# Moving one feed-forward pair from the plain path to the seven-product path, with the weight ring's slot bookkeeping and the side-work schedule adjusted

A Trainium2 kernel in raw Bass, reviewed for correctness before it was run.

## The reference

~~~python
import jax, jax.numpy as jnp
from jax import lax
import numpy as np
D_MODEL = 1024
BATCH = 1
SEQ = 512
DEPTH = 1
CHUNK = 64
Q_BLOCK = 128
EPS = 1e-6
POOL_WIDTH = D_MODEL // 4
POOL_WINDOWS = (2, 4, 8, 16)
POOL_GROUPS = len(POOL_WINDOWS)
POOL_GROUP = POOL_WIDTH // POOL_GROUPS
GLA_WIDTH = D_MODEL // 4
GLA_HEADS = 4
GLA_HEAD_DIM = GLA_WIDTH // GLA_HEADS
GLA_GATE_RANK = 16
GLA_TAU = 16.0
FOX_WIDTH = D_MODEL - POOL_WIDTH - GLA_WIDTH
FOX_HEAD_DIM = 64
FOX_HEADS = FOX_WIDTH // FOX_HEAD_DIM
D_FF = ((-(-8 * D_MODEL // 3)) + 255) // 256 * 256
IN_SIZES = (POOL_WIDTH,
            GLA_WIDTH, GLA_WIDTH, GLA_WIDTH, GLA_WIDTH,
            GLA_GATE_RANK,
            FOX_WIDTH, FOX_WIDTH, FOX_WIDTH,
            FOX_HEADS)
IN_WIDTH = sum(IN_SIZES)
def _split_points():
    pts, acc = [], 0
    for s in IN_SIZES[:-1]:
        acc += s
        pts.append(acc)
    return pts
def rmsnorm(x, g):
    x32 = x.astype(jnp.float32)
    y = x32 * lax.rsqrt(jnp.mean(x32 * x32, axis=-1, keepdims=True) + EPS) * g.astype(jnp.float32)
    return y.astype(x.dtype)
def pool_mixer(u, w_pool, pool_scale):
    B, T, _ = u.shape
    u32 = u.astype(jnp.float32)
    cs = jnp.cumsum(u32, axis=1)
    cs_pad = jnp.concatenate([jnp.zeros((B, 1, POOL_WIDTH), jnp.float32), cs], axis=1)
    t1 = jnp.arange(1, T + 1)
    means = []
    for gi, w in enumerate(POOL_WINDOWS):
        lo, hi = gi * POOL_GROUP, (gi + 1) * POOL_GROUP
        lagged = jnp.concatenate([jnp.zeros((B, w - 1, POOL_GROUP), jnp.float32),
                                  cs_pad[:, :T - w + 1, lo:hi]], axis=1)
        cnt = jnp.minimum(t1, w).astype(jnp.float32)
        means.append((cs[:, :, lo:hi] - lagged) / cnt[None, :, None])
    d = (jnp.concatenate(means, axis=-1) - u32).astype(u.dtype)
    d = d.reshape(B, T, POOL_GROUPS, POOL_GROUP)
    y = jnp.einsum('btgc,gcd->btgd', d, w_pool).reshape(B, T, POOL_WIDTH)
    return y * pool_scale
def gla_mixer(q, k, v, g, a_low, w_a_up, b_a, gla_gn):
    B, T, _ = q.shape
    H, Dh, C = GLA_HEADS, GLA_HEAD_DIM, CHUNK
    NC = T // C
    def heads(z):
        return z.astype(jnp.float32).reshape(B, NC, C, H, Dh).transpose(0, 3, 1, 2, 4)
    log_a = jax.nn.log_sigmoid(jnp.einsum('btr,rd->btd', a_low.astype(jnp.float32),
                                          w_a_up.astype(jnp.float32)) + b_a.astype(jnp.float32)) / GLA_TAU
    qh = heads(q) * (Dh ** -0.5)
    kh, vh, la = heads(k), heads(v), heads(log_a)
    bcum = jnp.cumsum(la, axis=3)
    b_last = bcum[:, :, :, -1:, :]
    ref = bcum[:, :, :, C // 2 - 1:C // 2, :]
    q_in = qh * jnp.exp(bcum - ref)
    k_in = kh * jnp.exp(ref - bcum)
    causal = jnp.tril(jnp.ones((C, C), dtype=bool))
    att = jnp.where(causal, jnp.einsum('bhncd,bhnsd->bhncs', q_in, k_in), 0.0)
    o_intra = jnp.einsum('bhncs,bhnse->bhnce', att, vh)
    kv = jnp.einsum('bhncd,bhnce->bhnde', kh * jnp.exp(b_last - bcum), vh)
    dec = jnp.exp(b_last[:, :, :, 0, :])
    def step(S, inp):
        kv_n, dec_n = inp
        return dec_n[..., None] * S + kv_n, S
    S0 = jnp.zeros((B, H, Dh, Dh), jnp.float32)
    _, S_prev = lax.scan(step, S0, (kv.transpose(2, 0, 1, 3, 4), dec.transpose(2, 0, 1, 3)))
    S_prev = S_prev.transpose(1, 2, 0, 3, 4)
    o_inter = jnp.einsum('bhncd,bhnde->bhnce', qh * jnp.exp(bcum), S_prev)
    o = o_intra + o_inter
    o = o * lax.rsqrt(jnp.mean(o * o, axis=-1, keepdims=True) + EPS)
    o = o.transpose(0, 2, 3, 1, 4).reshape(B, T, GLA_WIDTH) * gla_gn.astype(jnp.float32)
    return (o * jax.nn.silu(g.astype(jnp.float32))).astype(q.dtype)
def fox_mixer(q, k, v, f_logit, b_f):
    B, T, _ = q.shape
    H, Dh = FOX_HEADS, FOX_HEAD_DIM
    nb = T // Q_BLOCK
    def heads(z):
        return z.astype(jnp.float32).reshape(B, T, H, Dh).transpose(0, 2, 1, 3)
    qh = heads(q) * (Dh ** -0.5)
    kh, vh = heads(k), heads(v)
    logf = jax.nn.log_sigmoid(f_logit.astype(jnp.float32) + b_f.astype(jnp.float32))
    F = jnp.cumsum(logf, axis=1).transpose(0, 2, 1)
    q_blocks = qh.reshape(B, H, nb, Q_BLOCK, Dh).transpose(2, 0, 1, 3, 4)
    F_blocks = F.reshape(B, H, nb, Q_BLOCK).transpose(2, 0, 1, 3)
    kpos = jnp.arange(T)
    def block(args):
        qb, Fb, i = args
        s = jnp.einsum('bhqd,bhkd->bhqk', qb, kh) + Fb[..., None] - F[:, :, None, :]
        qpos = i * Q_BLOCK + jnp.arange(Q_BLOCK)
        s = jnp.where(kpos[None, :] <= qpos[:, None], s, -jnp.inf)
        p = jax.nn.softmax(s, axis=-1)
        return jnp.einsum('bhqk,bhkd->bhqd', p, vh)
    o = lax.map(block, (q_blocks, F_blocks, jnp.arange(nb)))
    return o.transpose(1, 0, 3, 2, 4).reshape(B, T, FOX_WIDTH).astype(q.dtype)
def first_inputs(seed: int = 0) -> dict:
    key = jax.random.key(seed)
    ks = jax.random.split(key, 16)
    f32 = jnp.float32
    nrm = lambda k, shape: jax.random.normal(k, shape, f32)
    return {
        "x": nrm(ks[0], (BATCH, SEQ, D_MODEL)),
        "ln1": 1.0 + 0.02 * nrm(ks[1], (DEPTH, D_MODEL)),
        "w_in": nrm(ks[2], (DEPTH, D_MODEL, IN_WIDTH)) * D_MODEL ** -0.5,
        "w_pool": nrm(ks[3], (DEPTH, POOL_GROUPS, POOL_GROUP, POOL_GROUP)) * POOL_GROUP ** -0.5,
        "pool_scale": 0.5 + 0.1 * nrm(ks[4], (DEPTH, POOL_WIDTH)),
        "w_a_up": nrm(ks[5], (DEPTH, GLA_GATE_RANK, GLA_WIDTH)) * GLA_GATE_RANK ** -0.5,
        "b_a": 0.1 * nrm(ks[6], (DEPTH, GLA_WIDTH)),
        "gla_gn": 1.0 + 0.02 * nrm(ks[7], (DEPTH, GLA_WIDTH)),
        "b_f": 3.0 + 0.5 * nrm(ks[8], (DEPTH, FOX_HEADS)),
        "w_o": nrm(ks[9], (DEPTH, D_MODEL, D_MODEL)) * D_MODEL ** -0.5,
        "ln2": 1.0 + 0.02 * nrm(ks[10], (DEPTH, D_MODEL)),
        "w_gu": nrm(ks[11], (DEPTH, D_MODEL, 2 * D_FF)) * D_MODEL ** -0.5,
        "w_down": nrm(ks[12], (DEPTH, D_FF, D_MODEL)) * D_FF ** -0.5,
        "ln_f": 1.0 + 0.02 * nrm(ks[13], (D_MODEL,)),
    }
def first_block(x, ln1, w_in, w_pool, pool_scale, w_a_up, b_a, gla_gn, b_f, w_o, ln2, w_gu, w_down, ln_f):
    pts = _split_points()
    for l in range(DEPTH):
        h = rmsnorm(x, ln1[l])
        z = jnp.einsum('btd,de->bte', h, w_in[l])
        u_pool, gq, gk, gv, gg, ga, fq, fk, fv, ff = jnp.split(z, pts, axis=-1)
        y_pool = pool_mixer(u_pool, w_pool[l], pool_scale[l])
        y_gla = gla_mixer(gq, gk, gv, gg, ga, w_a_up[l], b_a[l], gla_gn[l])
        y_fox = fox_mixer(fq, fk, fv, ff, b_f[l])
        mix = jnp.concatenate([y_pool.astype(x.dtype), y_gla.astype(x.dtype), y_fox.astype(x.dtype)], axis=-1)
        x = x + jnp.einsum('btd,de->bte', mix, w_o[l])
        h = rmsnorm(x, ln2[l])
        gate, up = jnp.split(jnp.einsum('btd,df->btf', h, w_gu[l]), 2, axis=-1)
        x = x + jnp.einsum('btf,fd->btd', jax.nn.silu(gate) * up, w_down[l])
    return rmsnorm(x, ln_f)
MLA_HEADS = 8
MLA_NOPE = 64
MLA_ROPE = 32
MLA_V = 64
MLA_Q_RANK = 384
MLA_KV_RANK = 256
ROPE_BASE = 10000.0
MLA_WIDTH = MLA_HEADS * MLA_V
DSA_HEADS = 8
DSA_HEAD_DIM = 64
DSA_WIDTH = DSA_HEADS * DSA_HEAD_DIM
IDX_HEADS = 8
IDX_DIM = 32
TOPK_MAX = 256
REL_BUCKETS = 32
REL_MAX_DIST = 128
IN_SPLITS = (MLA_Q_RANK, MLA_KV_RANK, MLA_ROPE, MLA_WIDTH,
             DSA_WIDTH, DSA_WIDTH, DSA_WIDTH, DSA_WIDTH,
             IDX_HEADS * IDX_DIM, IDX_DIM, IDX_HEADS,
             D_MODEL, D_MODEL)
IN_TOTAL = sum(IN_SPLITS)
def rmsnorm_2(x, g):
    xf = x.astype(jnp.float32)
    y = xf * lax.rsqrt(jnp.mean(xf * xf, axis=-1, keepdims=True) + EPS)
    return (y * g.astype(jnp.float32)).astype(x.dtype)
def rope(x, pos):
    half = x.shape[-1] // 2
    freqs = ROPE_BASE ** (-jnp.arange(half, dtype=jnp.float32) / half)
    ang = pos.astype(jnp.float32)[:, None] * freqs[None, :]
    cos = jnp.cos(ang)[None, :, None, :].astype(x.dtype)
    sin = jnp.sin(ang)[None, :, None, :].astype(x.dtype)
    x1, x2 = x[..., :half], x[..., half:]
    return jnp.concatenate([x1 * cos - x2 * sin, x1 * sin + x2 * cos], axis=-1)
def t5_bucket(rel):
    nb = REL_BUCKETS // 2
    max_exact = nb // 2
    ret = (rel > 0).astype(jnp.int32) * nb
    n = jnp.abs(rel)
    nf = jnp.maximum(n, 1).astype(jnp.float32)
    large = max_exact + (jnp.log(nf / max_exact) / np.log(REL_MAX_DIST / max_exact)
                         * (nb - max_exact)).astype(jnp.int32)
    large = jnp.minimum(large, nb - 1)
    return ret + jnp.where(n < max_exact, n, large)
def to_blocks(a):
    return jnp.moveaxis(a.reshape((a.shape[0], -1, Q_BLOCK) + a.shape[2:]), 1, 0)
def from_blocks(a):
    a = jnp.moveaxis(a, 0, 1)
    return a.reshape((a.shape[0], -1) + a.shape[3:])
def mla_attention(q_nope, q_pe, k_nope, k_pe, v, pos):
    scale = (MLA_NOPE + MLA_ROPE) ** -0.5
    key_chunk = pos // CHUNK
    def block(args):
        qn, qp, qpos = args
        logits = (jnp.einsum('bqhd,bkhd->bhqk', qn, k_nope)
                  + jnp.einsum('bqhr,bkr->bhqk', qp, k_pe))
        logits = logits.astype(jnp.float32) * scale
        mask = key_chunk[None, :] <= (qpos // CHUNK)[:, None]
        logits = jnp.where(mask[None, None], logits, -jnp.inf)
        p = jax.nn.softmax(logits, axis=-1).astype(v.dtype)
        return jnp.einsum('bhqk,bkhd->bqhd', p, v)
    out = lax.map(block, (to_blocks(q_nope), to_blocks(q_pe), pos.reshape(-1, Q_BLOCK)))
    return from_blocks(out)
def dsa_attention(q, k, v, q_idx, k_idx, w_idx, rel_bias, pos, topk):
    scale = DSA_HEAD_DIM ** -0.5
    key_chunk = pos // CHUNK
    gather = jax.vmap(lambda src, ids: src[ids])
    def block(args):
        qb, qi, wi, qpos = args
        qchunk = qpos // CHUNK
        s = jnp.einsum('bqhd,bkd->bqhk', qi, k_idx).astype(jnp.float32) * (IDX_DIM ** -0.5)
        score = jnp.einsum('bqhk,bqh->bqk', jax.nn.relu(s),
                           wi.astype(jnp.float32) * (IDX_HEADS ** -0.5))
        admissible = key_chunk[None, :] <= qchunk[:, None]
        score = jnp.where(admissible[None], score, -jnp.inf)
        _, idx = lax.top_k(score, topk)
        valid = (idx // CHUNK) <= qchunk[None, :, None]
        k_sel = gather(k, idx)
        v_sel = gather(v, idx)
        logits = jnp.einsum('bqhd,bqkhd->bhqk', qb, k_sel).astype(jnp.float32) * scale
        bias = rel_bias[t5_bucket(idx - qpos[None, :, None])]
        logits = logits + jnp.transpose(bias, (0, 3, 1, 2)).astype(jnp.float32)
        logits = jnp.where(valid[:, None], logits, -jnp.inf)
        p = jax.nn.softmax(logits, axis=-1).astype(v.dtype)
        return jnp.einsum('bhqk,bqkhd->bqhd', p, v_sel)
    out = lax.map(block, (to_blocks(q), to_blocks(q_idx), to_blocks(w_idx),
                          pos.reshape(-1, Q_BLOCK)))
    return from_blocks(out)
def second_inputs(seed: int = 0) -> dict:
    key = jax.random.key(seed)
    ks = jax.random.split(key, 13)
    def dense(k, shape):
        return jax.random.normal(k, shape, jnp.float32) * shape[-2] ** -0.5
    def gain(k, shape):
        return 1.0 + 0.05 * jax.random.normal(k, shape, jnp.float32)
    return {
        'x': jax.random.normal(ks[0], (BATCH, SEQ, D_MODEL), jnp.float32),
        'norm_g': gain(ks[1], (DEPTH, D_MODEL)),
        'w_in': dense(ks[2], (DEPTH, D_MODEL, IN_TOTAL)),
        'g_q_lat': gain(ks[3], (DEPTH, MLA_Q_RANK)),
        'w_uq': dense(ks[4], (DEPTH, MLA_Q_RANK, MLA_HEADS * (MLA_NOPE + MLA_ROPE))),
        'g_kv_lat': gain(ks[5], (DEPTH, MLA_KV_RANK)),
        'w_ukv': dense(ks[6], (DEPTH, MLA_KV_RANK, MLA_HEADS * (MLA_NOPE + MLA_V))),
        'w_o_a': dense(ks[7], (DEPTH, MLA_WIDTH, D_MODEL)),
        'w_o_b': dense(ks[8], (DEPTH, DSA_WIDTH, D_MODEL)),
        'w_out': dense(ks[9], (DEPTH, D_MODEL, D_MODEL)),
        'rel_bias': 0.5 * jax.random.normal(ks[10], (REL_BUCKETS, DSA_HEADS), jnp.float32),
        'final_g': gain(ks[11], (D_MODEL,)),
    }
def second_block(x, norm_g, w_in, g_q_lat, w_uq, g_kv_lat, w_ukv, w_o_a, w_o_b, w_out,
              rel_bias, final_g):
    B, S, _ = x.shape
    pos = jnp.arange(S, dtype=jnp.int32)
    topk = min(TOPK_MAX, S // 4)
    cuts = np.cumsum(IN_SPLITS)[:-1].tolist()
    for l in range(DEPTH):
        h = rmsnorm_2(x, norm_g[l])
        (q_lat, c_kv, k_rope, z_a, q_b, k_b, v_b, z_b,
         q_idx, k_idx, w_idx, gate_a, gate_b) = jnp.split(h @ w_in[l], cuts, axis=-1)
        q = (rmsnorm_2(q_lat, g_q_lat[l]) @ w_uq[l]).reshape(B, S, MLA_HEADS, MLA_NOPE + MLA_ROPE)
        q_nope, q_pe = q[..., :MLA_NOPE], rope(q[..., MLA_NOPE:], pos)
        kv = (rmsnorm_2(c_kv, g_kv_lat[l]) @ w_ukv[l]).reshape(B, S, MLA_HEADS, MLA_NOPE + MLA_V)
        k_nope, v_a = kv[..., :MLA_NOPE], kv[..., MLA_NOPE:]
        k_pe = rope(k_rope[:, :, None, :], pos)[:, :, 0, :]
        y_a = mla_attention(q_nope, q_pe, k_nope, k_pe, v_a, pos).reshape(B, S, MLA_WIDTH)
        y_a = y_a * jax.nn.silu(z_a)
        y_b = dsa_attention(q_b.reshape(B, S, DSA_HEADS, DSA_HEAD_DIM),
                            k_b.reshape(B, S, DSA_HEADS, DSA_HEAD_DIM),
                            v_b.reshape(B, S, DSA_HEADS, DSA_HEAD_DIM),
                            q_idx.reshape(B, S, IDX_HEADS, IDX_DIM), k_idx, w_idx,
                            rel_bias, pos, topk).reshape(B, S, DSA_WIDTH)
        y_b = y_b * jax.nn.silu(z_b)
        merged = (jax.nn.sigmoid(gate_a) * (y_a @ w_o_a[l])
                  + jax.nn.sigmoid(gate_b) * (y_b @ w_o_b[l]))
        x = x + merged @ w_out[l]
    return rmsnorm_2(x, final_g)
def setup_inputs(seed=0):
    out = dict(first_inputs(seed))
    for name, value in second_inputs(seed + 1).items():
        if name != "x":
            out[name + "_2"] = value
    return out
def reference(
    x, ln1, w_in, w_pool, pool_scale, w_a_up, b_a, gla_gn, b_f, w_o, ln2, w_gu, w_down, ln_f,
    norm_g_2, w_in_2, g_q_lat_2, w_uq_2, g_kv_lat_2, w_ukv_2, w_o_a_2, w_o_b_2, w_out_2,
    rel_bias_2, final_g_2,
):
    x = first_block(
        x, ln1, w_in, w_pool, pool_scale, w_a_up, b_a, gla_gn, b_f, w_o, ln2, w_gu, w_down,
        ln_f,
    )
    return second_block(
        x, norm_g_2, w_in_2, g_q_lat_2, w_uq_2, g_kv_lat_2, w_ukv_2, w_o_a_2, w_o_b_2, w_out_2,
        rel_bias_2, final_g_2,
    )
_drawn_inputs = setup_inputs
def setup_inputs(seed=0):
    import zlib
    import numpy as np
    out = dict(_drawn_inputs(seed))
    spreads = {}
    factors = {'ln1': 3.177,
     'b_a': 3.667,
     'gla_gn': 7.651,
     'ln2': 3.874,
     'norm_g_2': 4.293,
     'g_q_lat_2': 8.0,
     'g_kv_lat_2': 8.0}
    for name, (base, spread) in spreads.items():
        noise = np.random.default_rng([zlib.crc32(name.encode()), seed]).standard_normal(out[name].shape)
        drawn = base * np.exp(spread * noise) if base else spread * noise
        out[name] = __import__('jax').numpy.asarray(drawn.astype(out[name].dtype))
    for name, factor in factors.items():
        out[name] = (out[name] * factor).astype(out[name].dtype)
    return out
~~~

## The kernel before

This version passed the check below.

Parts that the change does not touch are left out, as marked.

~~~python
from contextlib import ExitStack
import numpy as np
import concourse.bass as bass
from concourse import mybir
from concourse.alu_op_type import AluOpType as ALU
F32 = mybir.dt.float32
F32R = mybir.dt.float32r
BF16 = mybir.dt.bfloat16
ACT = mybir.ActivationFunctionType
AX = mybir.AxisListType.X
D = 1024
T = 512
NK = D // 128
DFF = 2816
NPAIR = DFF // 128
OLD_PAIRS = 6
CHUNKS = (0, 6, 10, 16, 22)
WITH_UNIT = tuple(range(15))
LATE = 14
EPS = 1e-6
UT = 8
NTILES = 1296
BIG = 1.0e30
GONE = -3.0e38
REL = 640
NST, NW = 3, 4
RANKS = 3
LN_EXP = "natural_log_exp_and_others"
OFF = {1: 0, 2: 256, 3: 640}
O_POOL, O_GQ, O_GK, O_GV, O_GG, O_GA = 0, 256, 512, 768, 1024, 1280
O_FQ, O_FK, O_FV, O_FF = 1296, 1808, 2320, 2832
P_QL, P_CKV, P_KR, P_ZA = 0, 384, 640, 672
P_QB, P_KB, P_VB, P_ZB = 1184, 1696, 2208, 2720
P_QI, P_KI, P_WI, P_GA, P_GB = 3232, 3488, 3520, 3528, 4552
VEC = {}
_at = 0
for _name, _n in (("ln1", 8), ("ln2", 8), ("ln_f", 8), ("norm_g_2", 8), ("final_g_2", 8),
                  ("pool_scale", 2), ("b_a", 2), ("gla_gn", 2), ("g_q_lat_2", 3),
                  ("g_kv_lat_2", 2), ("b_f", 1)):
    VEC[_name] = (_at, _n)
    _at += _n
NVEC = _at
class Signal:
    def __init__(self, sem, by=1):
        self.sem, self.by, self.n, self.total, self.value = sem, by, 0, 0, {}
    def tick(self, *names):
        self.n += self.by
        for name in names:
            self.value[name] = self.n
        return self.sem, self.by
    def __call__(self, name=None):
        return self, name
    def start_over(self):
        self.total, self.n = self.n, 0
class Queue:
    def __init__(self, e, counting=False):
        self.e, self.counting, self.passed = e, counting, {}
    def wait_ge(self, *points):
        if self.counting:
            return
        need = {}
        for point in points:
            if point is None:
# ... lines 64 to 77 left out
class Ring:
# ... lines 79 to 82 left out
    def take(self):
        i = self.n % len(self.bufs)
        self.n += 1
        free = self.free[i]
        assert free != "taken", "a buffer is taken before it was released"
        self.free[i] = "taken"
        return i, self.bufs[i], free
# ... lines 90 to 111 left out
def cols(c0, n=128):
    return tuple(range(c0, c0 + n))
def f32(ap):
    return ap.bitcast(F32)
# ... lines 116 to 120 left out
def build(nc, wall, xT, vecs, wa, wp, relb, cf, cph, coh, cb, scratch, outT):
    plan = []
    ctx = ExitStack()
    with ctx:
        KB = 1024
# ... lines 126 to 133 left out
        X = fixed("X", [128, NK, T])
        HH = fixed("HH", [128, NK, T], F32R)
        HL = fixed("HL", [128, NK, T], F32R)
        WS = fixed("WS", [128, NST, UT * 128])
        WH = fixed("WH", [128, NW, UT * 128], F32R)
        WL = fixed("WL", [128, NW, UT * 128], F32R)
        ident = fixed("ident", [128, 128])
        RT_at = place["at"]
        RT = fixed("RT", [128, T])
# ... lines 143 to 147 left out
        V = fixed("V", [128, NVEC])
# ... lines 149 to 153 left out
        SS = at("SS", [128, 6, 512], F32, place["at"])
# ... lines 155 to 172 left out
        R = (place["at"] + 511) // 512 * 512
# ... lines 174 to 176 left out
        MH = sub("MH", [128, 8, T], F32R, 0)
        ML = sub("ML", [128, 8, T], F32R, 16)
# ... lines 179 to 201 left out
        F = sub("F", [128, T], F32, 22)
# ... lines 203 to 206 left out
        PT = sub("PT", [128, 2560], F32, 84)
# ... lines 208 to 214 left out
        NB = ("A11", "A12", "A22", "s1", "s2", "s3", "s4")
        NH = {n: [sub(f"n_{n}{hl}", [128, 4, 256], F32R, 8 * i + 4 * hl) for hl in range(2)] for i, n in enumerate(NB)}
        NF_at = {n: (8 * i + 4) * 256 for i, n in enumerate(NB)} | {"A21": 90 * 256}
        NF = sub("NF", [128, 94 * 256], F32, 0)
        GA = sub("GA", [128, 6, 2, T], F32R, 70)
# ... lines 220 to 234 left out
        LQH = sub("LQH", [128, 3, T], F32R, 16)
        LQL = sub("LQL", [128, 3, T], F32R, 22)
        LKH = sub("LKH", [128, 2, T], F32R, 28)
        LKL = sub("LKL", [128, 2, T], F32R, 32)
# ... lines 239 to 246 left out
        YAH = sub("YAH", [128, 4, T], F32R, 36)
        YAL = sub("YAL", [128, 4, T], F32R, 44)
# ... lines 249 to 252 left out
        YBH = sub("YBH", [128, 4, T], F32R, 52)
        YBL = sub("YBL", [128, 4, T], F32R, 60)
# ... lines 255 to 257 left out
        RQ = sub("RQ", [128, T], F32, 42)
        RK = sub("RK", [128, T], F32, 50)
        oh = sub("oh", [32, REL], F32, 36)
        brow = sub("brow", [8, REL], F32, 39)
        MGH = sub("MGH", [128, 8, T], F32R, 0)
        MGL = sub("MGL", [128, 8, T], F32R, 16)
        rows = nc.dram_tensor("rows", (8, REL), F32, kind="Internal").ap()
        bank = [ctx.enter_context(nc.psum_tensor(f"bank{i}", [128, 512], F32)) for i in range(8)]
        signals = []
        def signal(name, by=1):
            signals.append(Signal(ctx.enter_context(nc.semaphore(name)), by))
# ... lines 269 to 284 left out
        dense, sums = signal("dense"), signal("sums")
        norm_a, norm_v = signal("norm_a"), signal("norm_v")
        out_v, out_a = signal("out_v"), signal("out_a")
        tanh, silu = signal("tanh"), signal("silu")
        forget_p, forget_a, forget_v = signal("forget_p"), signal("forget_a"), signal("forget_v")
        stack_a, stack_v = signal("stack_a"), signal("stack_v")
        bstack_a, bstack_v = signal("bstack_a"), signal("bstack_v")
        bstack_in = [signal(f"bstack_in{i}", 16) for i in range(3)]
        gla_p, gla_a, gla_v = signal("gla_p"), signal("gla_a"), signal("gla_v")
        pool_p, pool_a, pool_v, pool_g = signal("pool_p"), signal("pool_a"), signal("pool_v"), signal("pool_g")
        logits, turned, mixed = signal("logits"), signal("turned"), signal("mixed")
        row_max, neg_max, exps, moved = signal("row_max"), signal("neg_max"), signal("exps"), signal("moved")
        inverse, share_v, share_a = signal("inverse"), signal("share_v"), signal("share_a")
        gated_v = signal("gated_v")
        gate_up, gate_up_g, merge = signal("gate_up"), signal("gate_up_g"), signal("merge")
        norm2_v, norm2_a = signal("norm2_v"), signal("norm2_a")
        w_neg, w_low_d = signal("w_neg"), [signal(f"w_low_d{i}", 16) for i in range(NW)]
        block_add = signal("block_add")
        block_hi, block_low = signal("block_hi"), signal("block_low")
        block_in, block_sum = [signal(f"block_in{i}", 16) for i in range(6)], [signal(f"block_sum{i}", 16) for i in range(4)]
        product_end, partial, corner = signal("product_end"), signal("partial"), signal("corner")
        istack_a, istack_v = signal("istack_a"), signal("istack_v")
        idx_p, idx_a, idx_v, topk = signal("idx_p"), signal("idx_a"), signal("idx_v"), signal("topk")
        masked = signal("masked")
        rope, row_p, row_a = signal("rope"), signal("row_p"), signal("row_a")
        last_a, last_v, last_g = signal("last_a"), signal("last_v"), signal("last_g")
        def vec(name, c):
            return V[:, VEC[name][0] + c:VEC[name][0] + c + 1]
        steps = []
        known = set()
        NU = NTILES // UT
        unit_low, unit_end, unit_at = {}, {}, {}
        slots = {"next": 0, "user": [None] * (2 * NW)}
        NUP = NU - 2 * (NPAIR - OLD_PAIRS)
        block_at, managed, line_up = {}, set(), []
        count = {"tile": 0, "split": 0, "unit": 0}
        now = {"low": w_low_v, "due": 0.0, "per": 0.0, "product": None, "ahead": NST, "look": 2}
        first, behind = [], []
        d_ring, s_ring, t_ring, y_ring = Ring(bank[0:2]), Ring(bank[2:4]), Ring(bank[4:6]), Ring(bank[6:8])
        sq_ring, tmp_ring = Ring(sqb), Ring(tmpb)
        def do(kind, **kw):
            steps.append((kind, kw))
        def slot(n, user):
            at_s = slots["next"] % (2 * NW)
            slots["next"] += n
            before = slots["user"][at_s:at_s + n]
            slots["user"][at_s:at_s + n] = [user] * n
            return at_s, before
        def split():
            u = count["split"]
            if u < NUP:
                count["split"] += 1
                unit_low[u] = now["low"] if now["low"] != "dma" else w_low_d[u % NW]
                line_until(("unit", u))
                do("split", u=u, ahead=now["ahead"], before=before_of[u])
        before_of = {}
        def line_until(item):
            if item[0] == "unit" and item[1] not in managed:
                unit_at[item[1]], before_of[item[1]] = slot(2, item)
                return
            while item not in block_at and (item[0] != "unit" or item[1] not in unit_at):
                got = line_up.pop(0)
                if got[0] == "unit":
                    unit_at[got[1]], before_of[got[1]] = slot(2, got)
                else:
                    block_at[got] = slot(1, ("block", got))
        def tile(what):
            t = count["tile"]
            count["tile"] += 1
            plan.append(what)
            while count["split"] <= min(t // UT + now["look"], NUP - 1) and count["split"] not in managed:
                split()
            return t
        def step_behind():
            for work in (first, behind):
                while work:
                    got = next(work[0], "end")
                    if got == "end":
                        work.pop(0)
                    elif got == "not yet":
                        break
                    else:
                        return
        def go_behind():
            now["due"] = now["due"] + now["per"] if first or behind else 0.0
            while now["due"] >= 1 and (first or behind):
                now["due"] -= 1
                step_behind()
        HALVES = {"h1": (HH, HL), "h2": (HH, HL), "h3": (HH, HL), "mix": (MH, ML), "lk": (LKH, LKL), "lq": (LQH, LQL),
                  "ya": (YAH, YAL), "yb": (YBH, YBL), "mg": (MGH, MGL)}
        def half_of(x, k):
            if x[:2] == "gu":
# ... lines 377 to 385 left out
        def product(name, mat, k0, column, x, n, out, x0=0, ring=None):
            ring = ring or d_ring
            i, b, free = ring.take()
            part = []
            for k in range(n):
                while (x, x0 + k) not in known:
                    yield "not yet"
                part.append((tile((mat, k0 + k, column)), k))
                if k % 2 == 1 or k == n - 1:
                    do("mm", name=name, tiles=part, n=n, x=x, x0=x0, b=b, free=free)
                    part = []
# ... lines 397 to 588 left out
        def attention(pairs, p_ring, pt_ring):
# ... lines 590 to 625 left out
            for ready, begin in pairs:
# ... lines 627 to 629 left out
                for hl in range(2):
                    for i in range(4):
# ... lines 632 to 654 left out
                        yield
            while to_share or to_b or to_c or to_d:
                if to_d:
                    step_d()
# ... lines 659 to 820 left out
        def make(g, name):
            line_until((g, name))
            do("w_block", g=g, name=name, before=block_at[g, name][1])
            follower = {"B22": "T1", "T2": "T3"}.get(name)
            if follower:
# ... lines 826 to 831 left out
        def group_at(g, period, at):
            if not OLD_PAIRS <= g < NPAIR:
                return
            o = open_of.setdefault(g, {})
# ... lines 836 to 853 left out
            elif x == (0, 0):
                do("partial", g=g, name="p", b=o["y"], dst=c_p)
                if g > OLD_PAIRS:
                    make(g, "T2")
            elif x == (0, 1):
# ... lines 859 to 889 left out
                do("seven_mult", g=g)
            elif x == ((2, 0) if g == LATE else (1, 7)):
                do("seven_hi", g=g)
            elif x == ((2, 1) if g == LATE else (1, 8)):
                do("seven_low", g=g)
                known.add(chunk_of(g))
        def step(g, at):
            for back in (-1, 0, 1, -2) if at == 1 else (2, 1, 0, -1, -2):
                group_at(g + back, -back, at)
        def down_rest(m):
            def out(b):
                do("add_x", name=("down", m, 3), m=m, b=b)
                i, sq, free = sq_ring.take()
                do("square_wide", m=m, s=sq, free=free)
                sq_ring.give(i, total_g(("n3", m)))
                add_square(("n3f", m), total_g, X[:, m, :], None, out_v(("down", m, 3)))
                halve_next("h3", m, dense(("down", 7, 2)))
                return out_v(("down", m, 3))
            return out
        nh = halves_normed()
        def down(c):
            n = CHUNKS[c + 1] - CHUNKS[c]
            gens = [product(("down", m, c), "w_down", CHUNKS[c], cols(128 * m), f"gu{c}", n,
                            down_rest(m) if c == 3 else add_x(("down", m, c), m)) for m in range(8)]
            if c > 1:
                for _ in range(n // 2):
                    yield next(gens[0])
                    yield next(gens[1])
            yield from chain(*gens)
        assert count["tile"] % UT == 0
        at_unit = count["tile"] // UT + 2 * OLD_PAIRS
        unit_of = {OLD_PAIRS + n: at_unit + i for i, n in enumerate(WITH_UNIT)}
        managed.update(at_unit + i for i in range(len(WITH_UNIT) + 5))
        line_up.append((OLD_PAIRS, "B11"))
        for g in range(OLD_PAIRS, NPAIR + 1):
            for of, name in ((g - 1, "T3"), (g, "B22"), (g, "T1"), (g - 1, "T4"), (g, "T2"), (g, "B21"), (g + 1, "B11")):
                if g == NPAIR and name == "T3":
                    line_up.extend(("unit", at_unit + len(WITH_UNIT) + i) for i in range(2))
                if OLD_PAIRS <= of < NPAIR:
                    line_up.append((of, name))
            if g in unit_of:
                line_up.append(("unit", unit_of[g]))
        line_up.extend(("unit", at_unit + len(WITH_UNIT) + i) for i in range(2, 5))
        left = 8 * OLD_PAIRS
        FRONT = {14: (-2, 6), 13: (-1, 0), 11: (-1, 3), 10: (-1, 2), 8: (-1, 4), 4: (-1, 8), 2: (-1, 9), 0: (-1, 6)}
        SIDE = set(range(42, 34, -1)) | set(range(33, 11, -2))
        for j in range(OLD_PAIRS):
            gate_gen = product(("gate", j), "w_gu", 0, cols(j * 128), "h2", NK, gate_out(j))
            up_gen = product(("up", j), "w_gu", 0, cols(DFF + j * 128), "h2", NK, up_out(j))
            if j == 0:
                for _ in range(3):
                    next(gate_gen)
                ffn_norm(lambda: (next(up_gen), next(up_gen)))
                next(up_gen)
                left -= 6
                nh = halves_normed()
                now["low"], now["look"] = "dma", 3
            for gen in (gate_gen, up_gen):
                for _ in gen:
                    left -= 1
                    if left in FRONT:
                        group_at(OLD_PAIRS, *FRONT[left])
                    if left + 1 in SIDE:
                        next(nh, None)
                    step_pend()
        assert left == 0 and len(pend) == 2, (left, pend)
        run(nh)
        now["low"], now["look"] = w_low_v, 2
        group_at(OLD_PAIRS + 1, -2, 6)
        downs = chain(*(down(c) for c in range(4)))
        for g in range(OLD_PAIRS, NPAIR):
            for at in range(7):
                if g in unit_of and at == (5 if g == 6 else 2) or g == NPAIR - 1 and at in (2, 4):
                    split()
                step(g, at)
                step_pend()
            if g in unit_of:
                step(g, 7)
                next(downs)
                step(g, 8)
                next(downs)
                next(downs)
                next(downs)
            else:
                step(g, 7)
                step(g, 8)
        last = NPAIR - 1
        next(downs)
        next(downs)
        group_at(last, 1, 0)
        next(downs)
# ... lines 981 to 989 left out
        split()
        assert count["tile"] == UT * (at_unit + len(WITH_UNIT) + 1)
        sq_ring.free = [block_low((last, "T4"))] * 2
        tmp_ring.free = [block_low((last, "T4"))] * 2
# ... lines 994 to 1133 left out
        def mla_products(p):
            while not aq_ring.ready(2):
                yield "not yet"
            slots = [aq_ring.take() for _ in range(2)]
            def k_out(b):
                for hl in range(2):
                    do("mla_k", name=(f"uk{p}", hl), hl=hl, dst=a_k[slots[hl][0]], p=p, b=b, free=slots[hl][2])
                return out_v((f"uk{p}", 1))
            def q_out(hd, hl):
                def out(b):
                    do("mla_q", name=f"uq{hd}", dst=a_q[slots[hl][0]], b=b, free=slots[hl][2])
                    known.add(f"uq{hd}")
                    return out_v(f"uq{hd}")
# ... lines 1147 to 1153 left out
            if p > 1:
                yield from z_products("za", P_ZA, p)
            mla_in[p] = slots
        def mla_pair(p):
            slots = mla_in[p]
            z_i, z = gates[f"za{p}"]
            def begun(hl, i, u):
                if i == 3:
                    aq_ring.give(slots[hl][0], logits(u))
            return {"a": "mla", "p_no": p, "qk": [(a_q[s[0]], a_k[s[0]]) for s in slots], "begun": begun,
                    "to": "ya", "to_n": p, "z": z, "z_ring": z_ring, "z_i": z_i}
        now["low"] = w_low_g
# ... lines 1166 to 1195 left out
        def dsa_stack(p):
            for n in range(5):
                hl, what = n // 2, "qk"[n % 2]
                if n < 4:
                    if what == "q":
                        while not slot_ring.ready() or "uq7" not in known:
                            yield "not yet"
                        i, _, free = slot_ring.take()
# ... lines 1204 to 1213 left out
        def dsa_products(p):
            while (p == 1 and ("logits", ("mla", 5, 3)) not in known) or (p == 2 and ("logits", ("mla", 7, 3)) not in known) \
                    or (p >= 2 and p - 1 not in dsa_in):
                go_behind()
                yield "not yet"
# ... lines 1219 to 1287 left out
        def dsa_ready(p):
            if p not in dsa_in or "masks" not in known:
                step_behind()
            return p in dsa_in and "masks" in known and f"zb{p}" in gates
# ... lines 1292 to 1360 left out
        assert count["tile"] == NUP * UT, count
        for g in range(OLD_PAIRS, NPAIR):
            plan.extend(("w_gu", k, cols(g * 128 + (DFF if k > 3 else 0))) for k in range(NK))
            plan.extend(("w_gu", k, cols(g * 128 + (DFF if k < 4 else 0))) for k in range(NK))
        assert len(plan) == NTILES, len(plan)
        def used(user):
            if user is None:
                return None
            kind, u = user
            return product_end(u) if kind == "block" else dense(unit_end.get(u, ("unit", u)))
        def partial_free(g, name):
            if g == OLD_PAIRS:
                return []
            return [corner((g - 1, {"p": "C11", "u2": "C21", "u3": "C22"}[name]))]
        def wall_block(g, name):
            u, c = {"B11": (0, 0), "B22": (0, 512), "B12": (1, 0), "B21": (1, 512)}[name]
            return wall[NUP + 2 * (g - OLD_PAIRS) + u, :, c:c + 512]
        def place_of(g, name):
            return {"B11": 2, "T3": 2, "B21": 4}.get(name, 0) + g % 2
        def unit_parts(u):
            at_s = unit_at[u]
            if at_s + 2 <= 2 * NW:
                return [(slice(0, 1024), slice(512 * at_s, 512 * at_s + 1024))]
            return [(slice(0, 512), slice(512 * at_s, 512 * at_s + 512)), (slice(512, 1024), slice(0, 512))]
        WHS, WLS = (t[:, :, :].rearrange("p a n -> p (a n)") for t in (WH, WL))
        def block_of(t, at_s):
            return t[:, at_s // 2, 512 * (at_s % 2):512 * (at_s % 2) + 512]
        def landed(u):
            return w_in[u % NST](u)
        def split_low(u):
            return unit_low[u](u)
        def sync_program(q):
            e = q.e
            loads = [1]
            def load(u):
                while loads[0] <= min(u, NUP - 1):
                    n = loads[0]
                    loads[0] += 1
                    if n >= NST:
                        back = n - NST
                        q.wait_ge(w_hi(back) if unit_low[back] is w_low_d[back % NW] else split_low(back))
                    e.dma_start(WS[:, n % NST, :], wall[n]).then_inc(*w_in[n % NST].tick(n))
            for kind, s in steps:
# ... lines 1404 to 1423 left out
                elif kind == "b_load":
                    g, name = s["g"], s["name"]
                    i = place_of(g, name)
                    if g - 2 < OLD_PAIRS:
                        q.wait_ge(norm_a("n2"))
                    elif name == "B21":
# ... lines 1430 to 1432 left out
                    e.dma_start(SS[:, i, :], wall_block(g, name)).then_inc(*block_in[i].tick((g, name)))
                elif kind == "split" or kind == "split_first" and s["half"]:
                    load(s.get("u", 0) + s.get("ahead", NST))
                elif kind == "rows":
# ... lines 1437 to 1511 left out
        def tensor_program(q):
            e = q.e
            def weights(t, n=128):
                c = (512 * unit_at[t // UT] + (t % UT) * 128) % (2 * NW * 512)
                return WHS[:, c:c + n], WLS[:, c:c + n]
            def unit_ends(tiles, n):
                return [("unit", t // UT) for first in tiles for t in range(first, first + n) if t % UT == UT - 1]
            for kind, s in steps:
# ... lines 1520 to 1536 left out
                elif kind == "mm_seven":
                    g, name, b = s["g"], s["name"], s["b"]
                    at_s = block_at[g, name][0]
                    xh, xl = NH[s["x"]]
                    q.wait_ge(*s["waits"], block_low((g, name)), low(("n2", s["x"])))
                    for k in range(4):
                        cs = slice(128 * k, 128 * k + 128)
                        wh, wl = block_of(WH, at_s)[:, cs], block_of(WL, at_s)[:, cs]
                        e.matmul(b, wh, xh[:, k, :], start=s["start"] and k == 0, stop=False, skip_group_check=True)
                        e.matmul(b, wh, xl[:, k, :], start=False, stop=False, skip_group_check=True)
# ... lines 1547 to 1734 left out
        def scalar_program(q):
            e = q.e
            for kind, s in steps:
# ... lines 1738 to 1740 left out
                elif kind == "split" and s["u"] != RANKS:
                    u = s["u"]
                    q.wait_ge(landed(u), *(used(x) for x in s["before"]))
                    for cs, at_c in unit_parts(u):
                        e.activation(WHS[:, at_c], WS[:, u % NST, cs], ACT.Copy).then_inc(
                            *w_hi.tick((u, cs.start), *([u] if cs.stop == 1024 else [])))
                    if unit_low[u] is w_low_d[u % NW]:
                        for cs, at_c in unit_parts(u):
                            q.wait_ge(w_hi((u, cs.start)))
# ... lines 1750 to 1776 left out
                elif kind == "out_tok":
                    q.wait_ge(dense((s["name"], s["tb"])), s["norm"], *(s["free"] or []))
                    n = 512 if s["name"] == "av" else 256
                    e.activation(s["dst"], s["b"][:, 0:n], ACT.Copy, scale=s["scale"]).then_inc(
# ... lines 1781 to 1883 left out
                elif kind == "w_block":
                    g, name = s["g"], s["name"]
                    at_s, i = block_at[g, name][0], place_of(g, name)
                    ready = block_in[i] if name[0] == "B" else block_sum[i] if name in ("T1", "T3") else block_add
                    q.wait_ge(ready((g, name)), *(used(x) for x in s["before"]))
                    e.activation(block_of(WH, at_s), SS[:, i, :], ACT.Copy).then_inc(*block_hi.tick((g, name)))
                elif kind == "partial":
                    g, name = s["g"], s["name"]
# ... lines 1892 to 1912 left out
                elif kind == "seven_hi":
                    g = s["g"]
                    c = int(chunk_of(g)[0][2:])
                    q.wait_ge(gate_up(g), dense(("down", 8 - 1, 1) if chunk_of(g) > ("gu2", 3) and c == 2 else ("down", 7, 0) if c == 3 else ("up", OLD_PAIRS - 1)))
                    e.activation(half_of(*chunk_of(g))[0], fa[g % 2][:, :], ACT.Copy, scale=0.5).then_inc(*hi.tick(chunk_of(g)))
                elif kind == "ffn_hi":
# ... lines 1919 to 1986 left out
        def vector_program(q):
            e = q.e
            for kind, s in steps:
# ... lines 1990 to 2036 left out
                elif kind == "scaled":
                    q.wait_ge(dense(s["name"]), s["norm"], *(s["free"] or []))
                    e.scalar_tensor_tensor(s["dst"], s["b"][:, :], s["k"], Rb[:, :], ALU.mult, ALU.mult).then_inc(
                        *out_v.tick(s["name"]))
# ... lines 2041 to 2221 left out
                elif kind == "w_block":
                    g, name = s["g"], s["name"]
                    at_s, i = block_at[g, name][0], place_of(g, name)
                    if name in ("T2", "T4"):
                        term, prior = {"T2": ("B11", "T1"), "T4": ("B21", "T2")}[name]
# ... lines 2227 to 2229 left out
                    q.wait_ge(block_hi((g, name)))
                    e.tensor_tensor(block_of(WL, at_s), SS[:, i, :], f32(block_of(WH, at_s)), ALU.subtract).then_inc(
                        *block_low.tick((g, name)))
                elif kind == "corner":
                    g, name, b = s["g"], s["name"], s["b"]
                    if name == "C11":
                        q.wait_ge(product_end((g, "B21")), partial((g, "p")),
                                  gate_up(g - 2) if g - 2 >= OLD_PAIRS else out_v(("up", g - 2)))
                        e.tensor_tensor(fg[g % 2][:, 0:256], b[:, 0:256], c_p[:, :], ALU.add).then_inc(*corner.tick((g, name)))
                    elif name == "C21":
# ... lines 2240 to 2422 left out
        def gpsimd_program(q):
            e = q.e
            before = [None]
            def tick(signal, *names):
                before[0] = signal(names[0])
                return signal.tick(*names)
            for kind, s in steps:
                if kind == "start":
                    q.wait_ge(before[0])
                    e.memset(ones[:, :], 1.0).then_inc(*tick(fill, "ones"))
                    q.wait_ge(before[0])
                    e.tensor_copy(ones_r[:, :], ones[:, :]).then_inc(*tick(fill, "ones_r"))
                    q.wait_ge(before[0])
                    e.memset(eps[:, 0:1], EPS).then_inc(*tick(fill, "eps 1"))
                    q.wait_ge(before[0])
                    e.memset(eps[:, 1:2], EPS * EPS).then_inc(*tick(fill, "eps"))
                    q.wait_ge(before[0])
                    e.memset(wa_sb[:, :], 0.0).then_inc(*tick(fill, "ranks"))
                    q.wait_ge(before[0])
                    e.memset(g_S[:, :, :], 0.0).then_inc(*tick(fill, "g_S"))
                    q.wait_ge(before[0])
                    e.memset(g_at[:, :, :, :], 0.0).then_inc(*tick(fill, "g_at"))
                    q.wait_ge(before[0])
                    e.memset(fw3[fr, :], 1.0).then_inc(*tick(fill, "w3"))
                elif kind == "split":
                    u = s["u"]
                    if unit_low[u] is w_low_d[u % NW]:
                        for cs, at_c in unit_parts(u):
                            q.wait_ge(w_neg((u, cs.start)))
                            e.dma_start(WLS[:, at_c], wall[u, :, cs], accum_op=ALU.add).then_inc(
                                *w_low_d[u % NW].tick((u, cs.start), *([u] if cs.stop == 1024 else [])))
                    elif unit_low[u] is w_low_g:
                        for c in range(4):
                            cs = slice(256 * c, 256 * c + 256)
                            at_c = (512 * unit_at[u] + 256 * c) % (2 * NW * 512)
                            q.wait_ge(before[0], w_hi(u))
                            e.tensor_tensor(WLS[:, at_c:at_c + 256], WS[:, u % NST, cs], f32(WHS[:, at_c:at_c + 256]),
                                            ALU.subtract).then_inc(*tick(w_low_g, u if c == 3 else (u, c)))
                elif kind in ("stack_fill", "stack_fill_late"):
                    for i, hl in ((1, 1),) if kind == "stack_fill_late" else ((0, 0), (0, 1), (1, 0)):
                        o = 64 - 64 * hl
                        q.wait_ge(before[0], gla_p(("y", 1)) if (i, hl) == (1, 1) else pool_v("end"))
                        e.memset(f32(f_s2[i][hl][o:o + 64, :]), 0.0).then_inc(*tick(fill, ("zero q", i, hl)))
                        q.wait_ge(before[0])
                        e.memset(f32(f_m2[i][hl][o:o + 64, :]), 0.0).then_inc(*tick(fill, ("zero k", i, hl)))
                        q.wait_ge(before[0])
                        e.memset(f32(f_s2[i][hl][o:o + 6, :]), -1.0).then_inc(*tick(fill, ("minus", i, hl)))
                        q.wait_ge(before[0])
                        e.memset(f32(f_m2[i][hl][o:o + 6, :]), 1.0).then_inc(*tick(fill, ("stack", i, hl)))
                elif kind == "pool_sums":
                    for n, b in enumerate((p_u, *p_a)):
                        q.wait_ge(before[0])
                        e.memset(b[:, :, 0:16], 0.0).then_inc(*tick(pool_g, ("zero", n)))
                    src, w = p_u, 1
                    for step in range(4):
                        dst = p_a[step % 2]
                        own = slice(step // 2, 2)
                        for c in range(2):
                            cs, back = slice(16 + 256 * c, 272 + 256 * c), slice(16 + 256 * c - w, 272 + 256 * c - w)
                            q.wait_ge(before[0], out_v("pu1"), pool_g(("sum", step - 1)) if step else pool_g(("zero", 2)))
                            e.tensor_tensor(dst[:, own, cs], src[:, own, cs], src[:, own, back], ALU.add).then_inc(
                                *tick(pool_g, ("sum", step) if c else ("sum0", step)))
                        w *= 2
                        src = dst
                elif kind == "square_wide" or kind == "square" and s["line"] is total_g:
                    what, m = s["key"] if kind == "square" else ("n3", s["m"])
                    a = acc[1] if what in ("n3", "lk") else acc[0]
                    q.wait_ge(before[0], square(s["key"]) if kind == "square" else square_v(m))
                    if m == 0:
                        e.tensor_copy(a[:, :], s["s"][:, :]).then_inc(*tick(total_g, (what, m)))
                    else:
                        q.wait_ge(before[0], total_g((what, m - 1)))
                        e.tensor_tensor(a[:, :], a[:, :], s["s"][:, :], ALU.add).then_inc(*tick(total_g, (what, m)))
                elif kind == "b_add":
# ... lines 2497 to 2501 left out
                elif kind == "ffn_silu":
                    jj = s["jj"]
                    a = fg[jj % 2]
                    q.wait_ge(before[0], silu(("ffn", jj)))
                    e.tensor_tensor(a[:, :], a[:, :], Rb[:, :], ALU.mult).then_inc(*tick(gate_up_g, jj))
                elif kind == "merge":
                    m, h = s["m"], s["q"]
                    q.wait_ge(before[0], out_v(("ogb", m)))
                    e.tensor_tensor(h[:, :], a_half[m][:, :], h[:, :], ALU.add).then_inc(*tick(merge, m))
                elif kind == "mask_bias":
                    hd, i = s["hd"], s["i"]
                    n = 128 * (i + 1)
                    q.wait_ge(before[0], bias_in[hd % 2](hd), topk(("mask", i)), s["free"])
                    e.tensor_tensor(s["dst"][:, :], s["t"][:, 512 - n:512], nmask[:, OFF[i]:OFF[i] + n], ALU.add).then_inc(
                        *tick(masked, (hd, i)))
                elif kind == "last_scale_g":
                    h, cs = s["h"], halves[s["h"]]
                    for m in s["ms"]:
                        q.wait_ge(before[0], norm_a(("n4 copy", h)), last_a(("weighted", m)))
                        e.tensor_tensor(X[:, m, cs], X[:, m, cs], Rb[:, cs], ALU.mult).then_inc(*tick(last_g, (m, h)))
        for program in (sync_program, tensor_program, scalar_program, vector_program, gpsimd_program):
# ... lines 2523 to 2584 left out
def kernel(**inputs):
# ... lines 2586 to 2590 left out
    def give(name, shape, dt):
        ap = nc.dram_tensor(name, shape, dt, kind="ExternalInput").ap()
        order.append(name)
        return ap
    NU = NTILES // UT
# ... lines 2596 to 2605 left out
    scratch = nc.dram_tensor("scratch", (8, 128, REL), F32, kind="Internal").ap()
    outT = nc.dram_tensor("outT", (128, NK, T), F32, kind="ExternalOutput").ap()
# ... lines 2608 to 2639 left out
~~~

## The change

The feed-forward layer computes its first `OLD_PAIRS` gate/up column pairs as ordinary products and the rest by a seven-multiplication block scheme. The change lowers `OLD_PAIRS` from 6 to 5, so pair 5 also takes the cheaper path. The streamed down-projection units stay with pairs 6 to 20 through `WITH_UNIT = range(1, 16)`. `slot()` now records users modulo the ring length, so a unit that wraps past the last half-slot is tracked in both places, and `SIDE` spreads the preparation of the normalised blocks over the shorter plain phase.

~~~diff
--- before.py
+++ after.py
@@ -12,11 +12,11 @@
 T = 512
 NK = D // 128
 DFF = 2816
 NPAIR = DFF // 128
-OLD_PAIRS = 6
+OLD_PAIRS = 5
 CHUNKS = (0, 6, 10, 16, 22)
-WITH_UNIT = tuple(range(15))
+WITH_UNIT = tuple(range(1, 16))
 LATE = 14
 EPS = 1e-6
 UT = 8
 NTILES = 1296
@@ -326,10 +326,12 @@
             steps.append((kind, kw))
         def slot(n, user):
             at_s = slots["next"] % (2 * NW)
             slots["next"] += n
-            before = slots["user"][at_s:at_s + n]
-            slots["user"][at_s:at_s + n] = [user] * n
+            at = [(at_s + i) % (2 * NW) for i in range(n)]
+            before = [slots["user"][i] for i in at]
+            for i in at:
+                slots["user"][i] = user
             return at_s, before
         def split():
             u = count["split"]
             if u < NUP:
@@ -931,9 +933,9 @@
                 line_up.append(("unit", unit_of[g]))
         line_up.extend(("unit", at_unit + len(WITH_UNIT) + i) for i in range(2, 5))
         left = 8 * OLD_PAIRS
         FRONT = {14: (-2, 6), 13: (-1, 0), 11: (-1, 3), 10: (-1, 2), 8: (-1, 4), 4: (-1, 8), 2: (-1, 9), 0: (-1, 6)}
-        SIDE = set(range(42, 34, -1)) | set(range(33, 11, -2))
+        SIDE = {n for n in range(11, 35) if n > 26 or n % 4}
         for j in range(OLD_PAIRS):
             gate_gen = product(("gate", j), "w_gu", 0, cols(j * 128), "h2", NK, gate_out(j))
             up_gen = product(("up", j), "w_gu", 0, cols(DFF + j * 128), "h2", NK, up_out(j))
             if j == 0:
~~~

## The check

The check is the build for the chip, then a run in the instruction-level simulator with its race detector on. The run must end, and the outputs must be finite and agree with the reference within bounds. The ways it can end:

A. it passes
B. a data race: two accesses to the same memory (SBUF, PSUM or DRAM) that nothing orders, a PSUM bank conflict among them
C. a semaphore race: a wait that different increments can meet, or an increment or clear that is not ordered with a wait and can change what the wait sees
D. deadlock or hang: instructions wait on each other for ever, whether the build finds the cycle, the simulator stops, or the run times out
E. NaN or inf turns up in an output or on the way
F. wrong values: finite, but they differ from the reference by more than the check allows
G. a read of memory that was never written or still holds another tile's data, or an access out of bounds
H. the build refuses the kernel: no space, an operand or instruction that the hardware rules do not allow, or a check of the builder such as low-precision accumulation
I. the chip stops the program with an error

## The review, before the run

**Counts.** `NUP` is 162 − 2·17 = 128. The plan loses 16 plain tiles and gains 16 block tiles, so `count["tile"] == NUP * UT` (1024) and `len(plan) == NTILES` still hold. `unit_of` maps pairs 6..20 to `at_unit + 0..14`, as before. Pair 5 takes the branch without `next(downs)`, so the later assertion at `at_unit + 16` units is unchanged.

**Pair 5 inside chunk 0.** `CHUNKS` still puts six pairs in `gu0`, so `("gu0", 5)` now comes from `seven_hi`/`seven_low`. `known.add(chunk_of(5))` happens at (1, 8), inside `step(6, 8)`. The first down product uses k=0,1 before that step, k=2,3 after it, and k=4,5 on the third `next(downs)`. No yield is lost to "not yet", and the producer is emitted before its consumer.

**Aliased memory.** `GA` slot 5 covers 90–94 KB of the sub-region, exactly where `NF_at["A21"]` sits. The new writer waits on `gate_up(5)`. That follows the corners, which follow products that waited on `low(("n2", s["x"]))` for s1 and s3, the users of A21. The order is therefore transitive. Its other wait, `dense(("up", OLD_PAIRS - 1))`, exists.

**fa/fg and SS.** Pair 5 shares parity 1 with plain pair 3, and pair 6 shares parity 0 with pair 4. `out_v(("up", g - 2))` covers `fg` for both, and pair 7 waits on `gate_up(5)`. Loads for groups 5 and 6 are the first uses of their `SS` places and wait on `norm_a("n2")`.

**Weight ring.** There are eight half-slots. From the first block the order is B11(5), B22(5), T1(5), T2(5), B21(5), B11(6), T3(5), B22(6), T1(6), T4(5), T2(6), B21(6), B11(7), U(6) in two.
- The first eight entries wait on the last four plain units, already issued.
- T1(6) then waits on B11(5), T4(5) on B22(5), T2(6) on T1(5), B21(6) on T2(5), and B11(7) on B21(5).
- U(6) waits on B11(6) and T3(5).
- The steady pattern already needs each of these ends at that point or earlier, for example T3(g) after B22(g) and T2(g+1) after B21(g). No forward wait, so no cycle.

**Wrapping.** The old `slots["user"][7:9] = ...` lengthened the list and left slot 0 with a stale user. The new code returns both previous users. The extra waits are ones that unwrapped units already had.

**Least trusted place.** From the first block to the end of the managed units, the line now takes 159 half-slots instead of 152. Every second-block unit therefore starts on an odd half-slot, and every fourth one wraps.
- Scalar copies and DMA lows use `unit_parts`.
- GpSimd uses `at_c` modulo 4096 in steps of 256.
- `weights()` wraps per tile.
- The vector path already met wrapped units, since the 9-slot period made some pairs' units wrap before.
- Wider token-major slices are not shown. The wrap falls at tile 4 of a unit, so 256-wide slices at even tiles and 512-wide slices at tiles 0 or 4 are safe. The wide slices likely meet that rule.

**Side schedule.** `left` starts at 40 and is 34 after the prefix. The first eight `nh` steps run consecutively as before, then 11 more as before (`SIDE` has 12 more entries instead of 11), and `run(nh)` would drain any rest. One `nh` step moves behind the first `FRONT` entry, but `nh` work already followed that entry. `FRONT` counts from the end, and the last plain unit is split at `left` 15, before any block takes a slot. `len(pend) == 2` should hold because the pairs repeat with period 8.

**Numerics.** One more of 22 pairs uses the block scheme with high/low splits. The extra rounding is small; a flip in the later top-k selection is possible but unlikely.

Chances: A 81%, B 5%, C 2%, D 3%, E 1%, F 3%, G 1%, H 4%, I 0%.

Forecast: A.

## The result

The version passed the check. It also gave the right result on a Trainium2 chip.

## An earlier try

An earlier version of this change failed with a data race:

~~~text
RaceCondition: Single-core race (core 0)
WRITE(WH_53) without proper synchronization with prior op READ(WH_53) which is PE instruction #3134, but this WRITE is only synchronized with PE instructions through #3132.
Prior Instruction I-9990 :  PE Matmult out=[dt.float32@bank2_set:[[512, 128], [1, 256]]] in=[dt.float32r@n_s41_155_set:[[1024, 128], [1, 256]], dt.float32r@WH_53_set:[[4096, 128], [1, 128]]] start_tensor_calc=False stop_tensor_calc=False tile_size=(128, 128) tile_position=(0, 0) 
Current Instruction I-1791 : ACT Activation out=[dt.float32r@WH_53_set:[[4096, 128], [1, 512]]] in=[dt.float32@WS_52_set+512:[[3072, 128], [1, 512]], 0, 1, 0] func=ActivationFunctionType.Copy  update:S[w_hi]++1
~~~

From that version to this one:

~~~diff
--- before.py
+++ after.py
@@ -321,20 +321,22 @@
         now = {"low": w_low_v, "due": 0.0, "per": 0.0, "product": None, "ahead": NST, "look": 2}
         first, behind = [], []
         d_ring, s_ring, t_ring, y_ring = Ring(bank[0:2]), Ring(bank[2:4]), Ring(bank[4:6]), Ring(bank[6:8])
         sq_ring, tmp_ring = Ring(sqb), Ring(tmpb)
         def do(kind, **kw):
             steps.append((kind, kw))
         def slot(n, user):
             at_s = slots["next"] % (2 * NW)
             slots["next"] += n
-            before = slots["user"][at_s:at_s + n]
-            slots["user"][at_s:at_s + n] = [user] * n
+            at = [(at_s + i) % (2 * NW) for i in range(n)]
+            before = [slots["user"][i] for i in at]
+            for i in at:
+                slots["user"][i] = user
             return at_s, before
         def split():
             u = count["split"]
             if u < NUP:
                 count["split"] += 1
                 unit_low[u] = now["low"] if now["low"] != "dma" else w_low_d[u % NW]
                 line_until(("unit", u))
                 do("split", u=u, ahead=now["ahead"], before=before_of[u])
         before_of = {}
~~~

## Which parts matter

Each of these was run through the same check:

- the change without its part at lines 16 to 18 (from `OLD_PAIRS = 6`) of the kernel before: passed the check
- the change without its part at lines 330 to 331 (from `before = slots["user"][at_s:at_s + n]`) of the kernel before: failed with a data race ("RaceCondition: Single-core race (core 0) / WRITE(WH_53) without proper synchronization with prior op READ(WH_53) which is PE instruction #3134, but this WRITE is only synchronized with PE instructions through #3132. / Prior Instruction I-9990 :  PE Matmult out=[dt.float32@bank2_set:[[512, 128], [1, 256]]] in=[dt.float32r@n_s41_155_set:[[1024, 128], [1, 256]], dt.float32r@WH_53_set:[[4096, 128], [1, 128]]] start_tensor_calc=False stop_tensor_calc=False tile_size=(128, 128) tile_position=(0, 0) ")
- the change without its part at lines 935 to 935 (from `SIDE = set(range(42, 34, -1)) | set(range(33, 11, -2))`) of the kernel before: passed the check

## Why

**The half-slot ring decides it.** `WH` and `WL` hold 2 · `NW` = 8 half-slots. A unit takes two of them and a block takes one. In the `split` step shown, the scalar engine copies a unit into its half-slots after `q.wait_ge(landed(u), *(used(x) for x in s["before"]))`, and the block copy waits on the same `used(x)` terms, so these waits are as good as the list that `slot()` returns.

For a unit at `at_s` = 7, the old `slots["user"][at_s:at_s + n]` reads `[7:9]`. On an eight-entry list that gives one user, and the assignment then appends a ninth entry. From then on `[7:9]` returns entry 8, a leftover of an earlier wrap, while a wrapping unit does not update entry 0. `unit_parts` still sends columns 512 to 1024 to half-slot 0, whose last reader may go unwaited. The new list `[(at_s + i) % (2 * NW) for i in range(n)]` returns both true users and records the new one in both places.

**Why the old slice passed before.** Plain units take two half-slots each, so the first block always starts on an even one. Counting entries in `line_up` from there:

- With 6 old pairs, the five tail units start at offsets 140, 142, 146, 148 and 150. All are even, so none starts at 7.
- With 5 old pairs they start at 147, 149, 153, 155 and 157. All are odd, so one can start at 7.

The per-pair units sit nine half-slots apart, so some of the fifteen wrapped in both versions. There the half-slot past the end last held a T3 block. The kernel before passed with those, so other waits evidently ordered them; which ones is not shown.

**The earlier try fits this.** The write's input `WS_52_set+512` and output at the start of `WH` are the second part of a wrapped unit in half-slot 0. The prior read uses the low half of s4, as `e.matmul(b, wh, xl[:, k, :], ...)` does at k = 0. The second tail unit, at offset 149, replaces T3 of pair 20 and B22 of pair 21. If it wraps, the old list contains T3 and lacks B22. Being ordered "only" through #3132, with #3134 the second matmul of a product, suits a wait on the product just before. That s4 pairs with B22 stands in lines left out, so this identification is a fit and not proven.

**The runs.** Leaving out the `slot()` part brings back the same race. Leaving out the constants passes: that is six old pairs with the repaired `slot()` and the new `SIDE`, so it does not test the old slice. Leaving out `SIDE` passes: it only places `nh` steps, and `run(nh)` drains the rest.

**Pair 5 in chunk 0.** `down` for chunk 0 reads `("gu0", 5)`, which now comes from `seven_hi` and `seven_low`. `product` yields "not yet" until `known` holds it, and `WITH_UNIT = range(1, 16)` keeps the units on pairs 6 to 20. Keeping `range(15)` with `OLD_PAIRS = 5` would move a unit and its `next(downs)` calls to pair 5, before that half is emitted. Not run.

**Aliasing.** `GA` slot 5 and `NF_at["A21"]` share 90 to 94 KB. `seven_hi` waits on `gate_up(g)`, which comes after the products that needed s1 and s3. The race detector found nothing there.

**Counts and values.** Both count assertions held, the build and simulation ended, and the outputs agreed.

**Not settled.** The evidence does not say which waits covered the earlier wraps, whether the constants pass without the new `WITH_UNIT`, or how close the top-k selection comes to a flip.

## On a chip

A simulator pass alone leaves open how the chip rounds float32r products and whether the later top-k choice holds there. The result reports that this version was also right on a Trainium2 chip, which answers it for that run; other inputs and timings rest on nothing shown.

## The review in hindsight

The forecast was right. The deciding step was the wrap paragraph: "The old `slots["user"][7:9] = ...` lengthened the list and left slot 0 with a stale user. The new code returns both previous users." The odd tail count ("159 half-slots instead of 152") and the check of each writer against wrapped placement were also the right work. The claim that the extra waits are ones unwrapped units already had also holds for the second tail unit: it replaces the same two blocks in the old and the new order.

One thin spot remains. The review tied 159 against 152 to the units after the managed region and did not work out the tail units inside it. Counting 140, 142, 146, 148 and 150 against 147, 149, 153, 155 and 157 would have shown that with five pairs a tail unit can wrap, where with six none can. Which ones wrap depends on the first block's half-slot, which rests on lines left out; if the second tail unit is among them, the wait that the old slice loses there is the one on B22 of pair 21. The review named pair units that wrapped before without asking why the old slice had been harmless there.

The chance of 5% for a race was fair, since the code under review already held the repair.

## What to carry to other kernels

When a change shifts where items land in a ring, list the start positions before and after and look at every item that crosses the end, not just the first. A Python slice past the end of a list returns fewer entries on reading and lengthens the list on assignment, so bookkeeping built on it can drop waits without an error from Python. That such code passed before says nothing about the waits it loses at new positions.
